# Two half-bank score slots and a two-step lag for the memory attentions that run inside the projection units

A Trainium2 kernel in raw Bass, reviewed for correctness before it was run.

## The reference

~~~python
import jax, jax.numpy as jnp
from jax import lax
import numpy as np
import math
D_MODEL = 1024
BATCH = 1
SEQ = 512
DEPTH = 2
N_A = DEPTH // 2
N_B = DEPTH - N_A
HEAD_DIM = 64
MEM_LEN = 256
N_MEM_HEADS = 4
MEM_WIDTH = N_MEM_HEADS * HEAD_DIM
MIX_WIDTH = D_MODEL - MEM_WIDTH
CONV_CH = MIX_WIDTH
CONV_WIDTH = 31
N_FOX_HEADS = MIX_WIDTH // HEAD_DIM
D_FF = 2816
FFN_CONV_WIDTH = 3
BLOCK_Q = 128
RMS_EPS = 1e-6
LN_EPS = 1e-5
def rmsnorm(x, g):
    xf = x.astype(jnp.float32)
    y = xf * lax.rsqrt(jnp.mean(xf * xf, axis=-1, keepdims=True) + RMS_EPS)
    return (y * g.astype(jnp.float32)).astype(x.dtype)
def layernorm(x, g, b):
    xf = x.astype(jnp.float32)
    mu = jnp.mean(xf, axis=-1, keepdims=True)
    var = jnp.mean(jnp.square(xf - mu), axis=-1, keepdims=True)
    y = (xf - mu) * lax.rsqrt(var + LN_EPS)
    return (y * g.astype(jnp.float32) + b.astype(jnp.float32)).astype(x.dtype)
def causal_dwconv(x, w, b):
    width, ch = w.shape
    y = lax.conv_general_dilated(
        x, w[:, None, :].astype(x.dtype), window_strides=(1,),
        padding=((width - 1, 0),), dimension_numbers=("NWC", "WIO", "NWC"),
        feature_group_count=ch)
    return y + b
def conformer_conv(u, b_glu, w_dw, b_dw, ln_g, ln_b):
    u = u + b_glu
    a, gate = jnp.split(u, 2, axis=-1)
    v = a * jax.nn.sigmoid(gate)
    v = causal_dwconv(v, w_dw, b_dw)
    v = layernorm(v, ln_g, ln_b)
    return jax.nn.silu(v)
def memory_attention(q, mem_k, mem_v):
    b, s, _ = q.shape
    qh = q.reshape(b, s, N_MEM_HEADS, HEAD_DIM)
    kh = mem_k.reshape(b, -1, N_MEM_HEADS, HEAD_DIM)
    vh = mem_v.reshape(b, -1, N_MEM_HEADS, HEAD_DIM)
    logits = jnp.einsum("bshd,bmhd->bhsm", qh, kh).astype(jnp.float32) * (HEAD_DIM ** -0.5)
    p = jax.nn.softmax(logits, axis=-1).astype(vh.dtype)
    o = jnp.einsum("bhsm,bmhd->bshd", p, vh)
    return o.reshape(b, s, MEM_WIDTH)
def forgetting_attention(q, k, v, cum_logf):
    b, s, h, dh = q.shape
    scale = dh ** -0.5
    outs = []
    for i in range(s // BLOCK_Q):
        q0 = i * BLOCK_Q
        kend = q0 + BLOCK_Q
        qb = q[:, q0:kend]
        kb = k[:, :kend]
        vb = v[:, :kend]
        logits = jnp.einsum("bqhd,bkhd->bhqk", qb, kb).astype(jnp.float32) * scale
        logits = logits + cum_logf[:, :, q0:kend, None] - cum_logf[:, :, None, :kend]
        qpos = q0 + jnp.arange(BLOCK_Q)
        kpos = jnp.arange(kend)
        logits = jnp.where(kpos[None, :] <= qpos[:, None], logits, -jnp.inf)
        p = jax.nn.softmax(logits, axis=-1).astype(vb.dtype)
        outs.append(jnp.einsum("bhqk,bkhd->bqhd", p, vb))
    return jnp.concatenate(outs, axis=1)
def conv_ffn(h, w_up, w_dw, b_dw, w_down):
    u = h @ w_up
    u = causal_dwconv(u, w_dw, b_dw)
    gate, val = jnp.split(u, 2, axis=-1)
    return (jax.nn.silu(gate) * val) @ w_down
def first_inputs(seed: int = 0) -> dict:
    key = jax.random.key(seed)
    ks = jax.random.split(key, 24)
    f32 = jnp.float32
    nrm = lambda k, shape, scale: jax.random.normal(k, shape, f32) * scale
    gain = lambda k, shape: 1.0 + 0.05 * jax.random.normal(k, shape, f32)
    d = D_MODEL
    return {
        "x": jax.random.normal(ks[0], (BATCH, SEQ, d), f32),
        "mem": jax.random.normal(ks[1], (BATCH, MEM_LEN, d), f32),
        "g_mix": gain(ks[2], (DEPTH, d)),
        "w_in_a": nrm(ks[3], (N_A, d, 2 * CONV_CH + MEM_WIDTH), d ** -0.5),
        "b_glu": nrm(ks[4], (N_A, 2 * CONV_CH), 0.02),
        "w_dw_a": nrm(ks[5], (N_A, CONV_WIDTH, CONV_CH), CONV_WIDTH ** -0.5),
        "b_dw_a": nrm(ks[6], (N_A, CONV_CH), 0.02),
        "ln_g": gain(ks[7], (N_A, CONV_CH)),
        "ln_b": nrm(ks[8], (N_A, CONV_CH), 0.02),
        "g_kv": gain(ks[9], (d,)),
        "w_kvf": nrm(ks[10], (d, 2 * MIX_WIDTH + N_FOX_HEADS), d ** -0.5),
        "b_f": 2.0 + 0.5 * jax.random.normal(ks[11], (N_FOX_HEADS,), f32),
        "w_in_b": nrm(ks[12], (N_B, d, MIX_WIDTH + MEM_WIDTH), d ** -0.5),
        "g_mem": gain(ks[13], (d,)),
        "w_mem_kv": nrm(ks[14], (DEPTH, d, 2 * MEM_WIDTH), d ** -0.5),
        "w_out": nrm(ks[15], (DEPTH, d, d), d ** -0.5),
        "g_ffn": gain(ks[16], (DEPTH, d)),
        "w_up": nrm(ks[17], (DEPTH, d, 2 * D_FF), d ** -0.5),
        "w_dw_f": nrm(ks[18], (DEPTH, FFN_CONV_WIDTH, 2 * D_FF), FFN_CONV_WIDTH ** -0.5),
        "b_dw_f": nrm(ks[19], (DEPTH, 2 * D_FF), 0.02),
        "w_down": nrm(ks[20], (DEPTH, D_FF, d), D_FF ** -0.5),
        "g_final": gain(ks[21], (d,)),
    }
def first_block(x, mem, g_mix, w_in_a, b_glu, w_dw_a, b_dw_a, ln_g, ln_b, g_kv, w_kvf, b_f,
              w_in_b, g_mem, w_mem_kv, w_out, g_ffn, w_up, w_dw_f, b_dw_f, w_down, g_final):
    bsz, seq, _ = x.shape
    mem_n = rmsnorm(mem, g_mem)
    k_sh = v_sh = cum_logf = None
    for l in range(DEPTH):
        h = rmsnorm(x, g_mix[l])
        mem_k, mem_v = jnp.split(mem_n @ w_mem_kv[l], 2, axis=-1)
        if l < N_A:
            p = h @ w_in_a[l]
            u, q_mem = p[..., :2 * CONV_CH], p[..., 2 * CONV_CH:]
            mix = conformer_conv(u, b_glu[l], w_dw_a[l], b_dw_a[l], ln_g[l], ln_b[l])
        else:
            if l == N_A:
                hk = rmsnorm(x, g_kv)
                kvf = hk @ w_kvf
                k_sh = kvf[..., :MIX_WIDTH].reshape(bsz, seq, N_FOX_HEADS, HEAD_DIM)
                v_sh = kvf[..., MIX_WIDTH:2 * MIX_WIDTH].reshape(bsz, seq, N_FOX_HEADS, HEAD_DIM)
                f_logit = (kvf[..., 2 * MIX_WIDTH:] + b_f).astype(jnp.float32)
                cum_logf = jnp.cumsum(jax.nn.log_sigmoid(f_logit), axis=1).transpose(0, 2, 1)
            p = h @ w_in_b[l - N_A]
            q, q_mem = p[..., :MIX_WIDTH], p[..., MIX_WIDTH:]
            q = q.reshape(bsz, seq, N_FOX_HEADS, HEAD_DIM)
            mix = forgetting_attention(q, k_sh, v_sh, cum_logf).reshape(bsz, seq, MIX_WIDTH)
        mem_o = memory_attention(q_mem, mem_k, mem_v)
        x = x + jnp.concatenate([mix, mem_o], axis=-1) @ w_out[l]
        x = x + conv_ffn(rmsnorm(x, g_ffn[l]), w_up[l], w_dw_f[l], b_dw_f[l], w_down[l])
    return rmsnorm(x, g_final)
GRID_W = 64
CHUNK = 128
Q_BLOCK = 128
D_A = D_MODEL // 2
H_A = 8
HD_A = D_A // H_A
D_B = D_MODEL // 2
H_B = D_B // HEAD_DIM
KV_HEADS = 2
Q_PER_KV = H_B // KV_HEADS
D_KV = KV_HEADS * HEAD_DIM
ROPE_AXIS_DIM = HEAD_DIM // 2
ROPE_THETA = 10000.0
EPS = 1e-6
SPLITS = (D_A, D_A, D_A, D_B, D_KV, D_KV, D_B)
D_IN = sum(SPLITS)
D_MIX = D_A + D_B
def rmsnorm_2(x, g):
    xf = x.astype(jnp.float32)
    y = xf * lax.rsqrt(jnp.mean(xf * xf, axis=-1, keepdims=True) + EPS)
    return (y * g.astype(jnp.float32)).astype(x.dtype)
def layernorm_2(x, g, b):
    xf = x.astype(jnp.float32)
    mu = jnp.mean(xf, axis=-1, keepdims=True)
    var = jnp.mean(jnp.square(xf - mu), axis=-1, keepdims=True)
    y = (xf - mu) * lax.rsqrt(var + EPS)
    return (y * g.astype(jnp.float32) + b.astype(jnp.float32)).astype(x.dtype)
def axial_rope_tables(seq_len):
    rows = seq_len // GRID_W
    row = jnp.broadcast_to(jnp.arange(rows, dtype=jnp.float32)[:, None], (rows, GRID_W)).reshape(-1)
    col = jnp.broadcast_to(jnp.arange(GRID_W, dtype=jnp.float32)[None, :], (rows, GRID_W)).reshape(-1)
    inv = ROPE_THETA ** (-jnp.arange(0, ROPE_AXIS_DIM, 2, dtype=jnp.float32) / ROPE_AXIS_DIM)
    ang_r = row[:, None] * inv[None, :]
    ang_c = col[:, None] * inv[None, :]
    return jnp.cos(ang_r), jnp.sin(ang_r), jnp.cos(ang_c), jnp.sin(ang_c)
def _rot_half(x, cos, sin):
    n = x.shape[-1] // 2
    c = cos[:, None, :].astype(x.dtype)
    s = sin[:, None, :].astype(x.dtype)
    x1, x2 = x[..., :n], x[..., n:]
    return jnp.concatenate([x1 * c - x2 * s, x2 * c + x1 * s], axis=-1)
def apply_axial_rope(x, tables):
    cr, sr, cc, sc = tables
    xr = _rot_half(x[..., :ROPE_AXIS_DIM], cr, sr)
    xc = _rot_half(x[..., ROPE_AXIS_DIM:], cc, sc)
    return jnp.concatenate([xr, xc], axis=-1)
def gmlp_group(u, v, ln_g, ln_b, ws, sb):
    b, s, _ = v.shape
    nc = s // CHUNK
    vn = layernorm_2(v, ln_g, ln_b).reshape(b, nc, CHUNK, H_A, HD_A)
    z = jnp.einsum('hij,bcjhd->bcihd', ws, vn) + sb.T[None, None, :, :, None]
    return u * z.reshape(b, s, D_A)
def gqa_axial_attention(q, k, v, qn_g, kn_g, tables):
    b, s, _ = q.shape
    q = rmsnorm_2(q.reshape(b, s, H_B, HEAD_DIM), qn_g)
    k = rmsnorm_2(k.reshape(b, s, KV_HEADS, HEAD_DIM), kn_g)
    v = v.reshape(b, s, KV_HEADS, HEAD_DIM)
    q = apply_axial_rope(q, tables)
    k = apply_axial_rope(k, tables)
    scale = HEAD_DIM ** -0.5
    nb = s // Q_BLOCK
    qb = q.reshape(b, nb, Q_BLOCK, KV_HEADS, Q_PER_KV, HEAD_DIM).transpose(1, 0, 2, 3, 4, 5)
    def attend(qblk):
        sc = jnp.einsum('bqkgd,bskd->bkgqs', qblk, k).astype(jnp.float32) * scale
        p = jax.nn.softmax(sc, axis=-1).astype(v.dtype)
        return jnp.einsum('bkgqs,bskd->bqkgd', p, v)
    o = lax.map(attend, qb)
    return o.transpose(1, 0, 2, 3, 4, 5).reshape(b, s, D_B)
def second_inputs(seed: int = 0) -> dict:
    key = jax.random.key(seed)
    ks = jax.random.split(key, 12)
    f32 = jnp.float32
    x = jax.random.normal(ks[0], (BATCH, SEQ, D_MODEL), f32)
    w_in = jax.random.normal(ks[1], (DEPTH, D_MODEL, D_IN), f32) * D_MODEL ** -0.5
    w_out = jax.random.normal(ks[2], (DEPTH, D_MIX, D_MODEL), f32) * D_MIX ** -0.5
    pre_g = 1.0 + 0.05 * jax.random.normal(ks[3], (DEPTH, D_MODEL), f32)
    post_g = 1.0 + 0.05 * jax.random.normal(ks[4], (DEPTH, D_MODEL), f32)
    ln_a_g = 1.0 + 0.05 * jax.random.normal(ks[5], (DEPTH, D_A), f32)
    ln_a_b = 0.02 * jax.random.normal(ks[6], (DEPTH, D_A), f32)
    spatial_w = jax.random.normal(ks[7], (DEPTH, H_A, CHUNK, CHUNK), f32) * CHUNK ** -0.5
    spatial_b = 1.0 + 0.05 * jax.random.normal(ks[8], (DEPTH, H_A, CHUNK), f32)
    q_norm_g = 1.0 + 0.05 * jax.random.normal(ks[9], (DEPTH, HEAD_DIM), f32)
    k_norm_g = 1.0 + 0.05 * jax.random.normal(ks[10], (DEPTH, HEAD_DIM), f32)
    return {"x": x, "w_in": w_in, "w_out": w_out, "pre_g": pre_g, "post_g": post_g,
            "ln_a_g": ln_a_g, "ln_a_b": ln_a_b, "spatial_w": spatial_w, "spatial_b": spatial_b,
            "q_norm_g": q_norm_g, "k_norm_g": k_norm_g}
def second_block(x, w_in, w_out, pre_g, post_g, ln_a_g, ln_a_b, spatial_w, spatial_b, q_norm_g, k_norm_g):
    seq_len = x.shape[1]
    tables = axial_rope_tables(seq_len)
    idx = list(np.cumsum(SPLITS)[:-1])
    for l in range(DEPTH):
        h = rmsnorm_2(x, pre_g[l])
        proj = jnp.einsum('bsd,de->bse', h, w_in[l])
        u_a, v_a, g_a, q, k, v, g_b = jnp.split(proj, idx, axis=-1)
        y_a = gmlp_group(u_a, v_a, ln_a_g[l], ln_a_b[l], spatial_w[l], spatial_b[l]) * jax.nn.silu(g_a)
        y_b = gqa_axial_attention(q, k, v, q_norm_g[l], k_norm_g[l], tables) * jax.nn.silu(g_b)
        y = jnp.concatenate([y_a, y_b], axis=-1)
        out = jnp.einsum('bse,ed->bsd', y, w_out[l])
        x = x + rmsnorm_2(out, post_g[l])
    return x
def setup_inputs(seed=0):
    out = dict(first_inputs(seed))
    for name, value in second_inputs(seed + 1).items():
        if name != "x":
            out[name + "_2"] = value
    return out
def reference(
    x, mem, g_mix, w_in_a, b_glu, w_dw_a, b_dw_a, ln_g, ln_b, g_kv, w_kvf, b_f, w_in_b, g_mem,
    w_mem_kv, w_out, g_ffn, w_up, w_dw_f, b_dw_f, w_down, g_final, w_in_2, w_out_2, pre_g_2,
    post_g_2, ln_a_g_2, ln_a_b_2, spatial_w_2, spatial_b_2, q_norm_g_2, k_norm_g_2,
):
    x = first_block(
        x, mem, g_mix, w_in_a, b_glu, w_dw_a, b_dw_a, ln_g, ln_b, g_kv, w_kvf, b_f, w_in_b,
        g_mem, w_mem_kv, w_out, g_ffn, w_up, w_dw_f, b_dw_f, w_down, g_final,
    )
    return second_block(
        x, w_in_2, w_out_2, pre_g_2, post_g_2, ln_a_g_2, ln_a_b_2, spatial_w_2, spatial_b_2,
        q_norm_g_2, k_norm_g_2,
    )
_drawn_inputs = setup_inputs
def setup_inputs(seed=0):
    import zlib
    import numpy as np
    out = dict(_drawn_inputs(seed))
    spreads = {}
    factors = {'ln_b': 2.724, 'g_mem': 6.029, 'ln_a_b_2': 3.948, 'q_norm_g_2': 8.0, 'k_norm_g_2': 8.0}
    for name, (base, spread) in spreads.items():
        noise = np.random.default_rng([zlib.crc32(name.encode()), seed]).standard_normal(out[name].shape)
        drawn = base * np.exp(spread * noise) if base else spread * noise
        out[name] = __import__('jax').numpy.asarray(drawn.astype(out[name].dtype))
    for name, factor in factors.items():
        out[name] = (out[name] * factor).astype(out[name].dtype)
    return out
~~~

## The kernel before

This version passed the check below.

Parts that the change does not touch are left out, as marked.

~~~python
from contextlib import ExitStack
import concourse.bass as bass
from concourse import mybir
P = 128
T = 512
TM = 256
D = 1024
KT = D // P
HD = 64
MIX = 768
MT = MIX // P
CW = 31
Q = 32
NQ = P // Q
PE_TAPS = (16, 16, 16, 16, 16, 24)
DVE_TAPS = tuple(CW - n for n in PE_TAPS)
ROOT_BITS = float(0x5F3759DF)
ROOT_SCALE = -1.0 / 8192
DFF = 2816
FT = DFF // P
QT = T // P
UNIT = KT * P
SLOTS = 4
LINE = 256
AHEAD = SLOTS - 1
N_FOX = 12
N_MEM = 4
N_GQA = 8
DA = 512
AT = DA // P
RMS_EPS = 1e-6
LN_EPS = 1e-5
EPS_2 = 1e-6
NEG = -1e30
UP_UNITS = 2 * FT
DOWN_PER_TILE = 3
DOWN_UNITS = DOWN_PER_TILE * KT
U_MEM0 = 0
U_QM0 = U_MEM0 + 4
U_GLU = U_QM0 + 2
U_MEM1 = U_GLU + 2 * MT
U_OUT0 = U_MEM1 + 4
U_UP0 = U_OUT0 + KT
U_DN0 = U_UP0 + UP_UNITS
U_B = U_DN0 + DOWN_UNITS
QM_UNIT, Q_UNIT, F_UNIT = 0, 2, 2 + MT
K_UNIT = (9, 10, 12, 14, 16, 18)
V_UNIT = (11, 13, 15, 17, 19, 20)
B_UNITS = F_UNIT + 1 + 2 * MT
U_OUT1 = U_B + B_UNITS
U_UP1 = U_OUT1 + KT
U_DN1 = U_UP1 + UP_UNITS
U_IN2 = U_DN1 + DOWN_UNITS
IN2_UNITS = DFF // P
ATT_FIRST = 9
STEP = 6
A_AT = [divmod(16 + 39 * i // 9, KT) for i in range(10)]
B_AT = [(3 + i, 4) for i in range(8)]
B_AT += [divmod(11 * KT + 40 * p // 3 + q, KT) for p in range(MT) for q in (0, 3, 6, 10)]
B_LATE = 7
L2_UNITS = IN2_UNITS + KT
UNITS = U_IN2 + 2 * L2_UNITS
def accs_before(u):
    n = u
    for first in (U_DN0, U_DN1):
        inside = min(max(u - first, 0), DOWN_UNITS)
        n -= inside - inside // DOWN_PER_TILE
    return n
PARAMS = {}
def _place_params():
    at = 0
    for name, n in (("g_mem", KT), ("g_mix0", KT), ("g_mix1", KT), ("b_glu", 2 * MT), ("w_dw_a", MT * CW),
                    ("b_dw_a", MT), ("ln_g", MT), ("ln_b", MT), ("g_kv", KT), ("b_f", 1), ("g_ffn0", KT),
                    ("g_ffn1", KT), ("w_dw_f0", 2 * FT * 3), ("w_dw_f1", 2 * FT * 3), ("b_dw_f0", 2 * FT),
                    ("b_dw_f1", 2 * FT), ("g_final", KT), ("pre_g0", KT), ("pre_g1", KT), ("post_g0", KT),
                    ("post_g1", KT), ("lna_g0", AT), ("lna_g1", AT), ("lna_b0", AT), ("lna_b1", AT),
                    ("qn0", 1), ("qn1", 1), ("kn0", 1), ("kn1", 1)):
        PARAMS[name] = at
        at += n
    return at
N_PARAMS = _place_params()
FIRST_PARAMS = 2 * KT
N_CONSTS = 3 * P + 2 + N_FOX + Q
HALF_TURN = [(p + 16) % Q for p in range(Q)]
# ... lines 85 to 96 left out
def two_blocks(nc, wstream, xT, memT, params, consts, rope, wsT, sbT, post_rows, out):
    f32, f32r, bf16 = mybir.dt.float32, mybir.dt.float32r, mybir.dt.bfloat16
    i32 = mybir.dt.int32
    ALU = mybir.AluOpType
    ACT = mybir.ActivationFunctionType
    AX = mybir.AxisListType
    MUL, ADD, SUB = ALU.mult, ALU.add, ALU.subtract
    ctx = ExitStack()
    with ctx:
        start = (nc.sbuf_base + 31) // 32 * 32
        cursor = [start]
        def put(name, shape, dt, at=None):
# ... lines 109 to 111 left out
            size = (size + 31) // 32 * 32
            where = cursor[0] if at is None else at
            if at is None:
                cursor[0] += size
            return nc.alloc_sbuf_tensor_at(name, shape, dt, offset=where)
# ... lines 117 to 137 left out
        k_hi = put("k_hi", [P, 2, T], f32r, mem_kv1_at)
        mem_kv1 = put("mem_kv1", [P, 4, TM], f32)
        sq_sum_fin = put("sq_sum_fin", [P, T], f32, mem_kv1_at)
        small = put("small", [P, 64], f32)
# ... lines 142 to 182 left out
        take = region()
        memx = take("memx", [P, KT, TM])
        mem_hi = take("mem_hi", [P, KT, TM], f32r)
        mem_lo = take("mem_lo", [P, KT, TM], f32r)
        squares_at = take.at()
        glu = take("glu", [P, MT, T + CW - 1])
        conv = take("conv", [P, MT, T])
        x_sq = put("x_sq", [P, KT, T], f32, squares_at)
        mem_sq = put("mem_sq", [P, KT, TM], f32, squares_at + KT * T * 4)
        assert squares_at + KT * (T + TM) * 4 <= take.at()
        qm0 = take("qm0", [P, 2, T])
        mem_kv0 = take("mem_kv0", [P, 4, TM])
        vm0 = take("vm0", [P, 2, TM])
        pt0_at = take.at()
        pt0 = [take(f"pt0_{i}", [P, 2, T]) for i in range(2)]
        part = [put(f"part{i}", [P, T], f32, pt0_at + i * T * 4) for i in range(NQ)]
        sqm_sum = take("sqm_sum", [P, TM])
        rstd_m = take("rstd_m", [P, TM])
        gate = [take(f"gate{i}", [P, T]) for i in range(2)]
        diag = [take(f"diag{i}", [P, max(PE_TAPS), Q]) for i in range(2)]
# ... lines 203 to 207 left out
        vf = take("vf", [P, QT, MIX])
        qm1 = take("qm1", [P, 2, T])
        vm1 = take("vm1", [P, 2, TM])
        pt1 = [[take(f"pt1_{n}_{i}", [P, QT, T]) for i in range(2)] for n in range(2)]
        fl = [take(f"fl{i}", [P, T]) for i in range(4)]
        gates = take("gates", [P, T], f32r)
# ... lines 214 to 239 left out
        pt_c = put("pt_c", [P, QT, QT, P], f32, pt_at)
        swap_c = [put(f"swap_c{i}", [P, 2, QT, P], f32, at)
                  for i, at in enumerate((pt_at + QT * T * 4, pt_at + 6 * T * 4, tok_at + 2 * T * 4, qk_at + 2 * T * 4,
                                          qk_at + 4 * T * 4))]
        def probs_of(batch):
            return prob_c[0] if batch % 2 == 0 else prob_c[1] if batch == 1 else prob_c[2]
        def swapped(batch, half):
            if batch % 2 == 0:
                return swap_c[half]
            return swap_c[4] if half else swap_c[2] if batch < 5 else swap_c[3]
        def o_sb(m):
            return pt2[m // QT][:, m % QT, :]
        banks = ctx.enter_context(nc.psum_tensor("banks", [P, 8, T], f32))
        two_banks = [banks[:, 2 * i:2 * i + 2, :] for i in range(4)]
        bank = [two_banks[i // 2][:, i % 2, :] for i in range(8)]
        acc = bank[0:2]
        b_stat, b_cast = bank[2], bank[3]
        b_s = [bank[0], bank[1], bank[4], bank[5]]
        b_vt = [bank[6], bank[7]]
        b_mix = bank[7]
        b_turn = [bank[7], bank[6]]
        b_key = bank[5]
        tight = ([two_banks[0], two_banks[2]], bank[6:8], bank[2:4])
        spaced = ([two_banks[1]], bank[4:6], bank[6:7])
        paired = ([two_banks[1], two_banks[2]], (), bank[6:7])
        b_part, b_fold = bank[4:8], bank[3]
        HEAD = (QT - 1) * P
        HEAD_BANKS = 6
        TURNED_LAST = QT - 1 + KT - HEAD_BANKS + 1
        LAST_BANKS = (bank[2], bank[3], bank[5], bank[6], bank[7])
        def turned_head(k):
            return bank[2 + k % HEAD_BANKS][:, 0:HEAD]
        def turned_last(k):
            n = len(LAST_BANKS)
            return LAST_BANKS[k % n][:, k // n * P:k // n * P + P]
        b_first = bank[2:6]
        b_second = [bank[6], bank[7], bank[0], bank[1]]
        g_post = qk[:, 0:2, :]
        def x_tokens(q, c):
            return x[:, QT * c:QT * c + QT, q * P:(q + 1) * P]
        def w_rows(w, slot, half):
            return w[slot][:].rearrange("p k c -> p (k c)")[:, half * T:(half + 1) * T]
        def sem(name):
            return ctx.enter_context(nc.semaphore(name))
        consts_in = sem("consts_in")
        gains_in = sem("gains_in")
        params_in = sem("params_in")
        ln_squared = sem("ln_squared")
        first_squared = sem("first_squared")
# ... lines 289 to 360 left out
        ya_ok = sem("ya_ok")
        o_down = sem("o_down")
        yb_ok = sem("yb_ok")
        xs_free = sem("xs_free")
# ... lines 365 to 375 left out
        def attention(name, heads, causal, q_of, k_of, v_of, pt, keys, gates, tile0, read, banks=tight):
            a = Attention()
            a.s, a.t, a.o = banks
            a.name, a.heads, a.causal, a.keys, a.gates, a.tile0 = name, heads, causal, keys, gates, tile0
            a.pts = pt
            a.q_of, a.k_of, a.v_of = q_of, k_of, v_of
            a.n = heads // 2 * QT
            a.i0 = sum(b.n for b in attentions)
            a.p0 = sum(b.heads // 2 for b in attentions)
            a.read, a.scale_rows, a.stacked = read, False, False
            attentions.append(a)
            return a
        def pt_of(a, p):
            return a.pts[(a.p0 + p) % len(a.pts)]
        def half(h):
            return slice(HD * (h % 2), HD * (h % 2) + HD)
        def mem_attention(name, qm, kv, vm, pt, read, banks=tight):
            return attention(
                name, N_MEM, False,
                lambda h, qt: qm[half(h), h // 2, qt * P:(qt + 1) * P],
                lambda h, nk: kv[half(h), h // 2, 0:nk],
                lambda h, kt: vm[:, kt, h * HD:(h + 1) * HD], pt, TM, None, MT, read, banks)
        (SP_A, SP_YA, SP_F0, SP_Q, SP_KV, SP_YF, SP_F1, SP_C0, SP_YC0, SP_C1, SP_C1_LAST, SP_YC1) = range(12)
        XF_A, XF_O0, XF_Q, XF_KV, XF_O1, XF_C = range(6)
        att_m0 = mem_attention("m0", qm0, mem_kv0, vm0, [pt0], lambda p: (o_down, p + 1), spaced)
        att_m1 = mem_attention("m1", qm1, mem_kv1, vm1, pt1, lambda p: (o_down, 2 + p + 1), spaced)
        att_f = attention(
            "fox", N_FOX, True,
            lambda h, qt: qf[half(h), h // 2, qt * P:(qt + 1) * P],
            lambda h, nk: kf[half(h), h // 2, 0:nk],
            lambda h, kt: vf[:, kt, h * HD:(h + 1) * HD], pt1, T, gates, 0,
            lambda p: (o_down, 4 + p + 1) if p < MT - 2 else (split_lo, KT * SP_YF + 2 + p + 1), spaced)
        att_g = [attention(
            f"gqa{l}", N_GQA, False,
            lambda h, qt: qk[half(h), h // 2, qt * P:(qt + 1) * P],
            lambda h, nk: qk[half(h), 4, 0:nk],
            lambda h, kt: vtok[:, kt, HD * (h % 2):HD * (h % 2) + HD], [], T, None, AT,
            lambda p, l=l: (yb_ok, AT * l + p + 1), paired) for l in range(2)]
        for a in att_g:
            a.scale_rows = True
            a.stacked = True
        def keys_of(a, qt):
            return (qt + 1) * P if a.causal else a.keys
        def steps_in(j):
            first = KT * (j - ATT_FIRST)
            return [(STEP * s - first, s) for s in range(att_g[0].n + 2) if 0 <= STEP * s - first < KT]
        def outputs_before(l):
            return 2 * att_g[0].p0 + 2 * (att_g[0].n // 2) * l
        def batch_turned(s):
            return s // 2 - 2 if s % 2 == 0 and s >= 4 else None
# ... lines 426 to 431 left out
        def b_block(i):
            return (att_m1, i) if i < att_m1.n else (att_f, i - att_m1.n)
        B_BLOCKS = att_m1.n + att_f.n
        def b_pair(i):
            p = (i - B_LATE) // QT
            if i < B_LATE or (i - B_LATE) % QT:
                return None
            return (att_m1, p) if p < 2 else (att_f, p - 2)
        def a_steps(j, k):
            return [i for i, at in enumerate(A_AT) if at == (j, k)]
        def b_steps(j, k):
            return [i for i, at in enumerate(B_AT) if at == (j, k)]
        def pair_ended(s):
            return (s - 5) // QT if s >= 5 and (s - 5) % QT == 0 else None
        NORMS = [("mem", KT, D, RMS_EPS), ("x", KT, D, RMS_EPS), ("ln", MT, MIX, LN_EPS), ("f0", KT, D, RMS_EPS),
# ... lines 447 to 451 left out
        for n, (name, tiles, _, _) in enumerate(NORMS):
            norm_at[name] = (n, count)
            count += tiles if name not in ("mem", "x", "ln") else 0
        STATS = ["mem", "x", "ln", "f0", "b", "f1", "fin", "pre0", "qk0", "ln0", "pre1", "qk1", "ln1"]
        stat_no = {name: i for i, name in enumerate(name for name in STATS if name != "pre0")}
        stat_no["pre0"] = stat_no["fin"]
        up_no = {name: i for i, name in enumerate(name for name in STATS if name not in ("pre0", "pre1"))}
        cast_no = {}
        count = 0
# ... lines 461 to 470 left out
        def _(sp):
# ... lines 472 to 507 left out
            for l in range(2):
                for batch in range(att_g[l].n // 2):
                    ahead = U_IN2 + l * L2_UNITS + ATT_FIRST + 2 * SLOTS - 1 + (3 * batch + 1) // 2
                    for u in range(loaded, min(ahead, UNITS)):
                        weights(u)
                    loaded = max(loaded, min(ahead, UNITS))
                    exchange(l, batch)
            for u in range(loaded, UNITS):
# ... lines 516 to 590 left out
        def _(act):
            A = nc.scalar.activation
# ... lines 593 to 633 left out
            def attend(a, hook):
                pairs = a.heads // 2
                for i in range(a.n + 5):
                    if 2 <= i <= a.n + 1:
                        odd_down(a, i - 2)
                    if i < a.n:
                        exponentials(a, i)
                    if i >= 8 and i % QT == 0 and i // QT - 2 < pairs:
                        hook(i // QT - 2)
            def exponentials(a, i):
# ... lines 644 to 660 left out
                for e in range(2):
                    n = 2 * (b % 2) + e
                    A(prob[b % 2][:, e, 0:nk], a.s[b % len(a.s)][:, e, 0:nk], ACT.Exp, bias=nmax[:, n:n + 1],
                      accum_out=rsum[:, n:n + 1]).then_inc(at_exp, 1)
            def odd_down(a, i):
                p, qt = i // QT, i % QT
                nt = keys_of(a, qt) // P
# ... lines 668 to 744 left out
            def mem_values_down(t):
                act.wait_ge(vt_up, VT_M0 + 2)
                values_down(VT_M0 + t, vm0[:, :, t * P:(t + 1) * P],
                            bank[5][:, t * TM:t * TM + TM].rearrange("p (k c) -> p k c", c=P))
            def parts_down(t):
                if t:
                    act.wait_ge(fold_up, NQ * t)
                for i in range(NQ):
                    act.wait_ge(part_up, NQ * t + i + 1)
                    A(part[i][:], b_part[i][:], ACT.Copy).then_inc(part_down, 1)
            def gate_sigmoid(t):
                act.wait_ge(acc_free, U_GLU + 2 * t + 2)
                A(gate[t % 2][:], gate[t % 2][:], ACT.Sigmoid, bias=col("b_glu", MT + t)).then_inc(gate_ok, 1)
            for j in range(2 * MT):
                high_for(U_GLU + j)
                if j == 1:
                    for t in range(2):
                        mem_values_down(t)
                if j == 2:
                    exponentials(att_m0, 0)
                if j >= 2 and j % 2 == 0:
                    gate_sigmoid(j // 2 - 1)
                if 7 <= j < 12:
                    parts_down(j - 7)
                for k in range(KT):
                    for i in a_steps(j, k):
                        if 0 < i < att_m0.n:
                            exponentials(att_m0, i)
                        if 1 <= i <= att_m0.n:
                            odd_down(att_m0, i - 1)
            gate_sigmoid(MT - 1)
            high_for(U_MEM1)
            for p in range(2):
                tile_free(XF_A, U_MEM1 - 1, p)
                act.wait_ge(o_down, p + 1)
                A(xs_hi[:, p, :], qm0[:, p, :], ACT.Copy).then_inc(split_hi, 1)
            high_for(U_MEM1 + 1)
            parts_down(MT - 1)
            act.wait_ge(ln_rows_up, 1)
            A(chan_sum[:], bank[2][:], ACT.Copy).then_inc(ln_rows_down, 1)
            high_for(U_MEM1 + 2)
            for t in range(MT):
                act.wait_ge(s_cent, t + 1)
                A(glu[:, t, 0:T], conv[:, t, :], ACT.Square).then_inc(ln_squared, 1)
            high_for(U_MEM1 + 3)
            act.wait_ge(ln_rows_up, 2)
            A(rstd_ln[:], bank[4][:], ACT.Copy).then_inc(ln_rows_down, 1)
            high_for(U_OUT0)
            for t in range(MT):
                if t < MT - 1:
                    act.wait_ge(s_norm, t + 1)
                else:
                    act.wait_ge(cast_down, cast_no["ln"] + 1)
                own.link(A(conv[:, t, :], conv[:, t, :], ACT.Silu, scale=col("ln_g", t), bias=col("ln_b", t)))
# ... lines 799 to 806 left out
            def y_high(k):
                tile_free(XF_KV, U_B + B_UNITS - 1, k)
                act.wait_ge(o_down, 2 + k + 1)
                src = qm1[:, k, :] if k < 2 else qf[:, k - 2, :]
                A(xs_hi[:, k, :], src, ACT.Copy).then_inc(split_hi, 1)
            def y_high_late(p):
# ... lines 813 to 815 left out
            for j in range(B_UNITS):
# ... lines 817 to 819 left out
                if j in (3, 4):
                    values_down(VT_M1 + j - 3, vm1[:, :, (j - 3) * P:(j - 2) * P],
                                b_mix[:, 0:TM].rearrange("p (k c) -> p k c", c=P))
                if j == F_UNIT + 1:
                    act.wait_ge(acc_free, accs_before(U_B) + F_UNIT + 1)
# ... lines 825 to 829 left out
                for k in range(KT):
                    for i in b_steps(j, k):
                        exponentials(*b_block(i))
                        if i:
                            odd_down(*b_block(i - 1))
                    if k == 3 and j - 1 in V_UNIT[:MT - 1]:
                        t = V_UNIT.index(j - 1)
# ... lines 837 to 841 left out
                    if j == B_UNITS - 1 and 2 <= k < 5:
                        y_high(k - 2)
            odd_down(*b_block(B_BLOCKS - 1))
            for k in range(3, KT - 2):
                y_high(k)
# ... lines 847 to 1013 left out
        def _(dve):
            V = nc.vector
# ... lines 1016 to 1110 left out
            def attend(a, hook):
                pairs = a.heads // 2
                for i in range(a.n + 5):
# ... lines 1114 to 1119 left out
                    if i >= 8 and i % QT == 0 and i // QT - 2 < pairs:
                        hook(i // QT - 2)
            def maxima(a, i):
                nk = keys_of(a, i % QT)
                b = a.i0 + i
# ... lines 1125 to 1134 left out
                else:
                    V.tensor_reduce(nmax[:, n:n + 2], scores_of, AX.X, ALU.max, negate=True).then_inc(at_max, 1)
            def inverses(a, i):
                b = a.i0 + i
                n = 2 * (b % 2)
# ... lines 1140 to 1142 left out
                V.reciprocal(rinv[:, n:n + 2], rsum[:, n:n + 2]).then_inc(at_inv, 1)
            def even_down(a, i):
                p, qt = i // QT, i % QT
                nt = keys_of(a, qt) // P
# ... lines 1147 to 1218 left out
            def mem_down(dst, j, first, src):
                dve.wait_ge(unit_used, first + j // 2 * 2 + 2)
                V.tensor_tensor(dst[:, j, :], src[:, j % 2 * TM:j % 2 * TM + TM], rstd_m[:], MUL).then_inc(acc_free, 1)
            dve.wait_ge(gains_in, 16)
            for k in range(KT):
# ... lines 1224 to 1237 left out
            V.tensor_reduce(sq_sum[:], x_sq[:].rearrange("p k t -> p t k"), AX.X, ADD).then_inc(first_summed, 1)
            spread("mem", rstd_m, TM)
            for j in range(4):
                mem_down(mem_kv0, j, U_MEM0, bank[4 + j // 2])
            invert("x")
            spread("x", rstd)
            for j in range(2):
                scaled(qm0[:, j, :], U_QM0 + j, factor=HD ** -0.5, bank=bank[2 + j])
            dve.wait_ge(params_in, 16)
            V.tensor_tensor(g_in[:], par[:, PARAMS["g_final"]:PARAMS["g_final"] + KT],
# ... lines 1248 to 1255 left out
                                       op0=ADD, op1=ADD).then_inc(conv_down, 1)
            def glu_product(t):
                dve.wait_ge(gate_ok, t + 1)
                V.scalar_tensor_tensor(out=glu[:, t, CW - 1:], in0=glu[:, t, CW - 1:], scalar=col("b_glu", t),
                                       in1=gate[t % 2][:], op0=ADD, op1=MUL).then_inc(glu_ok, 1)
                dve.wait_ge(glu_ok, t + 1)
            def conv_taps(t, first, end):
                even = {0: bank[7], 1: bank[7], 3: bank[2], 4: bank[2]}.get(t, chain[0])
                for tap in range(first, min(end, DVE_TAPS[t])):
                    c = (even, chain[1])[tap % 2][:]
                    window, weight = glu[:, t, tap:tap + T], col("w_dw_a", t * CW + tap)
                    if tap < 2:
                        own.did(V.tensor_scalar(c, window, weight, None, MUL))
                    else:
                        dve.wait_ge(dve_did, own.n - 1)
                        own.did(V.scalar_tensor_tensor(out=c, in0=window, scalar=weight, in1=c, op0=MUL, op1=ADD))
                    if tap == DVE_TAPS[t] - 1:
                        own.wait()
                        own.link(V.tensor_tensor(conv[:, t, :], even[:], chain[1][:], ADD))
            def mem_out_down(p):
                dve.wait_ge(at_o, 2 * p + 2)
                V.tensor_copy(qm0[:, p, :], att_m0.o[0][:]).then_inc(o_down, 1)
            for j in range(2 * MT):
                t = j // 2 - 1
                ahead = a_steps(j, 0) + a_steps(j, 1) if j in (2, 4) else []
                for i in ahead:
                    maxima(att_m0, i)
                    if i == 0:
                        inverses(att_m0, 0)
                        maxima(att_m0, 1)
                        even_down(att_m0, 0)
                if j >= 2 and j % 2 == 0:
                    own.wait()
                    glu_product(t)
                for k in range(KT):
                    at = KT * (j % 2) + k
                    for i in a_steps(j, k):
                        if 1 < i < att_m0.n and i not in ahead:
                            maxima(att_m0, i)
                        if 1 < i <= att_m0.n:
                            even_down(att_m0, i - 1)
                        if 1 < i < att_m0.n:
                            inverses(att_m0, i)
                        p = pair_ended(i)
                        if p is not None:
                            mem_out_down(p)
                    if t >= 0:
                        conv_taps(t, at, at + 1)
                    if (j, k) == (2, 2):
                        inverses(att_m0, 1)
                if 8 <= j < 12:
                    conv_finish(j - 8)
                scaled(glu[:, j // 2, CW - 1:] if j % 2 == 0 else gate[j // 2 % 2][:], U_GLU + j,
                       bank=bank[6] if j == 2 else None)
            glu_product(MT - 1)
            own.wait()
            conv_taps(MT - 1, 0, 5)
            conv_finish(MT - 2)
            conv_taps(MT - 1, 5, DVE_TAPS[MT - 1])
            conv_finish(MT - 1)
            layer_norm("ln", (0,), conv, MT, bank[2], Q)
            for p in range(2):
                dve.wait_ge(split_hi, KT * SP_YA + p + 1)
                V.tensor_tensor(xs_lo[:, p, :], qm0[:, p, :], xs_hi[:, p, :].bitcast(f32), SUB).then_inc(split_lo, 1)
            for j in range(4):
                mem_down(mem_kv1, j, U_MEM1, acc[j // 2])
            invert("ln")
            dve.wait_ge(cast_up, cast_no["ln"] + 1)
            for t in range(MT + 2):
                if t < MT:
                    ins = V.tensor_tensor(conv[:, t, :], conv[:, t, :], cast_bank("ln")[:], MUL)
                    ins.then_inc(s_norm if t < MT - 1 else cast_down, 1)
                if t >= 2:
                    dve.wait_ge(split_hi, KT * SP_YA + t + 1)
# ... lines 1330 to 1351 left out
            def out_down(a, p):
                dve.wait_ge(at_o, 2 * (a.p0 + p) + 2)
                dst = qm1[:, p, :] if a is att_m1 else qf[:, p, :]
                V.tensor_copy(dst, a.o[0][:]).then_inc(o_down, 1)
            def y_low(k):
                dve.wait_ge(split_hi, KT * SP_YF + k + 1)
                src = qm1[:, k, :] if k < 2 else qf[:, k - 2, :] if k < KT - 2 else att_f.o[0][:]
                V.tensor_tensor(xs_lo[:, k, :], src, xs_hi[:, k, :].bitcast(f32), SUB).then_inc(split_lo, 1)
            for j in range(B_UNITS):
                if j == F_UNIT + 2:
                    gate_logs()
                for k in range(KT):
                    for i in b_steps(j, k):
                        maxima(*b_block(i))
                        if j == F_UNIT + 2:
                            gate_sums()
                        late = b_pair(i)
                        if i and late is None:
                            even_down(*b_block(i - 1))
                        inverses(*b_block(i))
                        if late is not None:
                            even_down(*b_block(i - 1))
                            if late != (att_f, MT - 2):
                                out_down(*late)
# ... lines 1376 to 1382 left out
                if j < Q_UNIT:
                    scaled(qm1[:, j, :], u, factor=HD ** -0.5)
                elif j < F_UNIT:
                    scaled(qf[:, j - Q_UNIT, :], u, factor=HD ** -0.5)
# ... lines 1387 to 1395 left out
                if j == F_UNIT - 1:
                    kv_low(KT - 1)
            even_down(*b_block(B_BLOCKS - 1))
            for k in range(3, KT):
                y_low(k)
# ... lines 1401 to 1610 left out
        def _(pe):
            MM = nc.tensor.matmul
# ... lines 1613 to 1616 left out
            def unit(u, a, hi=xs_hi, lo=xs_lo, width=T, first=None, hook=None, g=0, first_sem=None, lead=0,
# ... lines 1618 to 1623 left out
                for k in range(KT):
# ... lines 1625 to 1627 left out
                    if first is not None:
                        pe.wait_ge(split_lo if first_sem is None else first_sem, first + min(k + lead, KT - 1) + 1)
                    last = products((acc[a % 2] if dst is None else dst)[:, 0:width], slot, k, hi[:, k, :], lo[:, k, :], k == 0, k == KT - 1)
                    if freed is not None and k < KT - 1:
# ... lines 1632 to 1759 left out
            def scores(a, i):
# ... lines 1761 to 1772 left out
                for e in range(2):
                    h = 2 * p + e
                    last = MM(dst[:, e, 0:nk], a.q_of(h, qt), a.k_of(h, nk), start=True, stop=not a.causal)
                    if not a.causal:
                        last.then_inc(at_s, 1)
                if a.causal:
# ... lines 1779 to 1783 left out
            def transposes(a, i):
                b = a.i0 + i
                for e in range(2):
# ... lines 1787 to 1792 left out
                    last.then_inc(at_t, 1)
            def output(a, p):
                n = a.p0 + p
                pe.wait_ge(at_pt_even, a.i0 + QT * (p + 1))
# ... lines 1797 to 1810 left out
            def attend(a):
                scores(a, 0)
                scores(a, 1)
                for i in range(a.n):
# ... lines 1815 to 1817 left out
                    if i and i % QT == 0:
                        output(a, i // QT - 1)
                output(a, a.heads // 2 - 1)
            def ffn(l, up, dn, name, no):
                a0 = accs_before(up)
# ... lines 1823 to 1865 left out
            def mem_unit(u, dst, first=None, before=()):
                pe.wait_ge(unit_lo, u + 1)
                for k in range(KT):
                    for at, step in before:
                        if at == k:
                            step()
                    if first is not None:
                        pe.wait_ge(memsplit_lo, k + 1)
                    last = products(dst, u % SLOTS, k, mem_hi[:, k, :], mem_lo[:, k, :], k == 0, k == KT - 1)
                last.then_inc(unit_used, 1)
            def first_unit():
                u, dst = U_MEM0, half_bank(bank[4], 0)
                pe.wait_ge(unit_hi, u + 1)
                for k in range(KT):
                    pe.wait_ge(memsplit_hi, k + 1)
                    MM(dst, w_hi[u % SLOTS][:, k, :], mem_hi[:, k, :], start=k == 0, stop=False)
                    pe.wait_ge(memsplit_lo, k + 1)
                    MM(dst, w_hi[u % SLOTS][:, k, :], mem_lo[:, k, :], start=False, stop=False)
                pe.wait_ge(unit_lo, u + 1)
                for k in range(KT):
                    last = MM(dst, w_lo[u % SLOTS][:, k, :], mem_hi[:, k, :], start=False, stop=k == KT - 1)
                last.then_inc(unit_used, 1)
            def half_bank(b, j):
                return b[:, j % 2 * TM:j % 2 * TM + TM]
            def a_step(i):
                if i < att_m0.n:
                    if i == 0:
                        pe.wait_ge(acc_free, U_GLU)
                    scores(att_m0, i)
                p = pair_ended(i)
                if p is not None:
                    output(att_m0, p)
                if i == 1:
                    pe.wait_ge(vt_down, VT_M0 + 2)
                if 1 <= i <= att_m0.n:
                    transposes(att_m0, i - 1)
            def ln_rows(dst, src, tiles):
                for t in tiles:
                    rows = slice(Q * (t % NQ), Q * (t % NQ) + Q)
                    last = MM(dst[rows, :], ones[:, 0:Q], src(t), start=t < NQ, stop=t + NQ >= MT)
                return last
            def ln_sums(first, end):
                pe.wait_ge(conv_down, end)
                return ln_rows(bank[2], lambda t: conv[:, t, :], range(first, end))
            def ln_total():
                pe.wait_ge(ln_rows_down, 1)
                MM(bank[2][:], ones, chan_sum[:], start=True, stop=True).then_inc(sum_up, 1)
            def ln_squares(first, end):
                pe.wait_ge(ln_squared, end)
                return ln_rows(bank[4], lambda t: glu[:, t, 0:T], range(first, end))
            def ln_stat():
                pe.wait_ge(ln_rows_down, 2)
                pe.wait_ge(stat_inv, stat_no["ln"])
                for q in range(QT):
                    last = MM(b_mix[:, q:q + 1], rstd_ln[:, q * P:(q + 1) * P], ones[:, 0:1], start=True, stop=True)
                last.then_inc(stat_up, 1)
            OUT0_BANK = (bank[2], bank[3], acc[0], acc[1])
            def out0_part(m, first, end):
                u = U_OUT0 + m
                if first == 0:
# ... lines 1926 to 1931 left out
            def mem_values_up(t):
                pe.wait_ge(acc_free, U_QM0)
                values_up(VT_M0 + t, mem_kv0[:, 2 + t, :], 2)
            def first_stat(name, *where):
                pe.wait_ge(consts_in, 16)
# ... lines 1937 to 1943 left out
            for j in range(2 * MT):
                before = [(k, lambda i=i: a_step(i)) for k in range(KT) for i in a_steps(j, k)]
                if j == 0:
                    before.append((7, lambda: stat("x")))
# ... lines 1948 to 1956 left out
                if j == 6:
                    pe.wait_ge(at_pt_even, att_m0.n)
                    pe.wait_ge(at_pt_odd, att_m0.n)
                    pe.wait_ge(o_down, 2)
                if 6 <= j < 11:
                    conv_parts(j - 6)
# ... lines 1963 to 1989 left out
            def b_step(i):
                if i < B_BLOCKS:
                    a, n = b_block(i)
                    if a is att_m1 and n == 0:
                        pe.wait_ge(acc_free, accs_before(U_B) + Q_UNIT)
                    if a is att_f and n == 0:
                        pe.wait_ge(f_done, 2)
                        pe.wait_ge(consts_b, 3)
                    if a is att_f and n % QT == 0:
                        pe.wait_ge(acc_free, accs_before(U_B) + K_UNIT[n // QT] + 1)
                    scores(a, n)
                late = b_pair(i)
                if late is not None and late != (att_f, MT - 2):
                    b_output(*late)
                if i:
                    transposes(*b_block(i - 1))
            def b_output(a, p):
                pe.wait_ge(vt_down, VT_M1 + 2 if a is att_m1 else VT_F + p + 1)
                output(a, p)
            def fox_values(t):
                pe.wait_ge(acc_free, accs_before(U_B) + V_UNIT[t] + 1)
                values_up(VT_F + t, vst[t % 2], QT)
            for j in range(B_UNITS):
# ... lines 2013 to 2019 left out
                if j in (2, 3):
                    values_up(VT_M1 + j - 2, mem_kv1[:, j, :], 2)
            two_units(U_OUT1, accs_before(U_OUT1), KT * SP_YF, before=[
                (0, lambda: b_step(B_BLOCKS)), (1, lambda: b_output(att_f, MT - 2)),
# ... lines 2024 to 2027 left out
            for l in range(2):
# ... lines 2029 to 2044 left out
                HEADS_AT = {
# ... lines 2046 to 2160 left out
def _stream(a):
# ... lines 2162 to 2164 left out
    f = np.tile(np.concatenate([kvf[:, 2 * MIX:], np.zeros((D, P // 4 - N_FOX), kvf.dtype)], 1), 4)
# ... lines 2166 to 2189 left out
def _params(a):
# ... lines 2191 to 2199 left out
    for l in range(2):
# ... lines 2201 to 2208 left out
        put(f"qn{l}", np.tile(a["q_norm_g_2"][l], 2))
        put(f"kn{l}", np.tile(a["k_norm_g_2"][l], 2))
# ... lines 2211 to 2218 left out
    put("b_f", np.tile(np.concatenate([a["b_f"], np.zeros(P // 4 - N_FOX, np.float32)]), 4))
    return cols
def _consts():
# ... lines 2222 to 2231 left out
    c[:, 3 * P + 2 + N_FOX:] = np.tile(np.eye(Q), (NQ, 1))
# ... lines 2233 to 2241 left out
def kernel(**inputs):
# ... lines 2243 to 2259 left out
    aps = {k: nc.dram_tensor(k, v.shape, mybir.dt.from_np(v.dtype), kind="ExternalInput").ap()
           for k, v in arrays.items()}
    out = nc.dram_tensor("out", (P, QT, 2, T), mybir.dt.float32, kind="ExternalOutput").ap()
# ... lines 2263 to 2266 left out
~~~

## The change

The memory attentions need only 256 key columns per head, so a score pair fills half of banks 2 and 3. The change splits that pair of banks into two score slots, so that the scores of one block can be issued before the previous block's exponentials have drained. In the first layer the transposes and copies trail the scores by two steps instead of one. `A_AT` gets an eleventh step to hold the longer tail, and the `ahead` steps on VectorE go away. The aim is to stop TensorE waiting for the maximum, exponential and inverse chain between projection matmuls.

~~~diff
--- before.py
+++ after.py
@@ -53,9 +53,9 @@
 U_IN2 = U_DN1 + DOWN_UNITS
 IN2_UNITS = DFF // P
 ATT_FIRST = 9
 STEP = 6
-A_AT = [divmod(16 + 39 * i // 9, KT) for i in range(10)]
+A_AT = [divmod(16 + 39 * i // 10, KT) for i in range(11)]
 B_AT = [(3 + i, 4) for i in range(8)]
 B_AT += [divmod(11 * KT + 40 * p // 3 + q, KT) for p in range(MT) for q in (0, 3, 6, 10)]
 B_LATE = 7
 L2_UNITS = IN2_UNITS + KT
@@ -260,8 +260,9 @@
         b_turn = [bank[7], bank[6]]
         b_key = bank[5]
         tight = ([two_banks[0], two_banks[2]], bank[6:8], bank[2:4])
         spaced = ([two_banks[1]], bank[4:6], bank[6:7])
+        halved = ([two_banks[1][:, :, 0:TM], two_banks[1][:, :, TM:T]], bank[4:6], bank[6:7])
         paired = ([two_banks[1], two_banks[2]], (), bank[6:7])
         b_part, b_fold = bank[4:8], bank[3]
         HEAD = (QT - 1) * P
         HEAD_BANKS = 6
@@ -396,10 +397,10 @@
                 lambda h, nk: kv[half(h), h // 2, 0:nk],
                 lambda h, kt: vm[:, kt, h * HD:(h + 1) * HD], pt, TM, None, MT, read, banks)
         (SP_A, SP_YA, SP_F0, SP_Q, SP_KV, SP_YF, SP_F1, SP_C0, SP_YC0, SP_C1, SP_C1_LAST, SP_YC1) = range(12)
         XF_A, XF_O0, XF_Q, XF_KV, XF_O1, XF_C = range(6)
-        att_m0 = mem_attention("m0", qm0, mem_kv0, vm0, [pt0], lambda p: (o_down, p + 1), spaced)
-        att_m1 = mem_attention("m1", qm1, mem_kv1, vm1, pt1, lambda p: (o_down, 2 + p + 1), spaced)
+        att_m0 = mem_attention("m0", qm0, mem_kv0, vm0, [pt0], lambda p: (o_down, p + 1), halved)
+        att_m1 = mem_attention("m1", qm1, mem_kv1, vm1, pt1, lambda p: (o_down, 2 + p + 1), halved)
         att_f = attention(
             "fox", N_FOX, True,
             lambda h, qt: qf[half(h), h // 2, qt * P:(qt + 1) * P],
             lambda h, nk: kf[half(h), h // 2, 0:nk],
@@ -769,10 +770,10 @@
                 for k in range(KT):
                     for i in a_steps(j, k):
                         if 0 < i < att_m0.n:
                             exponentials(att_m0, i)
-                        if 1 <= i <= att_m0.n:
-                            odd_down(att_m0, i - 1)
+                        if 2 <= i <= att_m0.n + 1:
+                            odd_down(att_m0, i - 2)
             gate_sigmoid(MT - 1)
             high_for(U_MEM1)
             for p in range(2):
                 tile_free(XF_A, U_MEM1 - 1, p)
@@ -1276,34 +1277,27 @@
                 dve.wait_ge(at_o, 2 * p + 2)
                 V.tensor_copy(qm0[:, p, :], att_m0.o[0][:]).then_inc(o_down, 1)
             for j in range(2 * MT):
                 t = j // 2 - 1
-                ahead = a_steps(j, 0) + a_steps(j, 1) if j in (2, 4) else []
-                for i in ahead:
-                    maxima(att_m0, i)
-                    if i == 0:
-                        inverses(att_m0, 0)
-                        maxima(att_m0, 1)
-                        even_down(att_m0, 0)
+                if j == 2:
+                    maxima(att_m0, 0)
+                    inverses(att_m0, 0)
                 if j >= 2 and j % 2 == 0:
                     own.wait()
                     glu_product(t)
                 for k in range(KT):
                     at = KT * (j % 2) + k
                     for i in a_steps(j, k):
-                        if 1 < i < att_m0.n and i not in ahead:
+                        if 0 < i < att_m0.n:
                             maxima(att_m0, i)
-                        if 1 < i <= att_m0.n:
-                            even_down(att_m0, i - 1)
-                        if 1 < i < att_m0.n:
+                        if 2 <= i <= att_m0.n + 1:
+                            even_down(att_m0, i - 2)
+                        if 0 < i < att_m0.n:
                             inverses(att_m0, i)
-                        p = pair_ended(i)
-                        if p is not None:
-                            mem_out_down(p)
+                        if i in (QT + 2, 2 * QT + 2):
+                            mem_out_down(i // QT - 1)
                     if t >= 0:
                         conv_taps(t, at, at + 1)
-                    if (j, k) == (2, 2):
-                        inverses(att_m0, 1)
                 if 8 <= j < 12:
                     conv_finish(j - 8)
                 scaled(glu[:, j // 2, CW - 1:] if j % 2 == 0 else gate[j // 2 % 2][:], U_GLU + j,
                        bank=bank[6] if j == 2 else None)
@@ -1891,15 +1885,14 @@
                 if i < att_m0.n:
                     if i == 0:
                         pe.wait_ge(acc_free, U_GLU)
                     scores(att_m0, i)
-                p = pair_ended(i)
-                if p is not None:
-                    output(att_m0, p)
-                if i == 1:
+                if i in (QT + 2, 2 * QT + 2):
+                    output(att_m0, i // QT - 1)
+                if i == 2:
                     pe.wait_ge(vt_down, VT_M0 + 2)
-                if 1 <= i <= att_m0.n:
-                    transposes(att_m0, i - 1)
+                if 2 <= i <= att_m0.n + 1:
+                    transposes(att_m0, i - 2)
             def ln_rows(dst, src, tiles):
                 for t in tiles:
                     rows = slice(Q * (t % NQ), Q * (t % NQ) + Q)
                     last = MM(dst[rows, :], ones[:, 0:Q], src(t), start=t < NQ, stop=t + NQ >= MT)
~~~

## The check

The check is the build for the chip, then a run in the instruction-level simulator with its race detector on. The run must end, and the outputs must be finite and agree with the reference within bounds. The ways it can end:

A. it passes
B. a data race: two accesses to the same memory (SBUF, PSUM or DRAM) that nothing orders, a PSUM bank conflict among them
C. a semaphore race: a wait that different increments can meet, or an increment or clear that is not ordered with a wait and can change what the wait sees
D. deadlock or hang: instructions wait on each other for ever, whether the build finds the cycle, the simulator stops, or the run times out
E. NaN or inf turns up in an output or on the way
F. wrong values: finite, but they differ from the reference by more than the check allows
G. a read of memory that was never written or still holds another tile's data, or an access out of bounds
H. the build refuses the kernel: no space, an operand or instruction that the hardware rules do not allow, or a check of the builder such as low-precision accumulation
I. the chip stops the program with an error

## The review, before the run

**Least trusted place: the score slots.** The new line is `halved = ([two_banks[1][:, :, 0:TM], two_banks[1][:, :, TM:T]], ...)`. `two_banks[1]` is banks 2 and 3, and the index `e` picks the bank. Slot 0 is columns 0–255 of both banks and slot 1 is columns 256–511 of the same two banks. The slots share no bytes, but they share both banks on all 128 partitions.

- Writer: TensorE, `MM(dst[:, e, 0:nk], ...)` in `scores`.
- Readers: VectorE `tensor_reduce` in `maxima`, then ScalarE `A(prob..., a.s[b % len(a.s)]..., ACT.Exp)`.
- Order: the guard in `scores` is not shown. The slot index is `b % len(a.s)`, so the guard presumably waits for the exponentials of block `b - len(a.s)`. With one slot that was block `b-1`. With two it is `b-2`, which is the purpose of the change.

With numbers, `A_AT` becomes (2,0), (2,3), (2,7), (3,3) and so on. At (2,3) TensorE issues `scores(1)` into columns 256–511. `maxima(0)` and `exponentials(0)` may still be reading columns 0–255 of the same banks.

No other edge closes this. `transposes(0)` now comes at step 2, after `scores(2)`. The accumulator hand-back (`acc_free`) reaches TensorE only through earlier drained units. In general `scores(i)` is unordered with `maxima(i-1)` and `exponentials(i-1)`.

The Trainium skill's PSUM page says a TensorE write and a ScalarE or VectorE access to one bank and quadrant collide even at disjoint columns. Synchronisation must therefore go by bank. The rest of the kernel follows that rule. `mem_down` waits `first + j // 2 * 2 + 2`, so both halves are written before either is read. `mem_values_down` waits `vt_up, VT_M0 + 2` even for t = 0.

`att_m1` gets `halved` too. `b_step(i)` issues `scores(i)` before `transposes(i-1)`, so the same pair is unordered there.

**Second doubt: `prob[b % 2]`.** Before, ScalarE ran `odd_down(i-2)` one step ahead of `exponentials(i)`, and VectorE ran `even_down(i-2)` before `maxima(i)`. The first implied that `transposes(i-2)` had finished reading the slot. Now `exponentials(i)` precedes `odd_down(i-2)`, and `maxima(i)` precedes `even_down(i-2)`. Safety rests on an explicit wait among the hidden lines of `exponentials`. If there is none, this is also a data race.

**Checked and sound**
- ScalarE read against VectorE read: `inverses(i)` needs the exponentials of block i and precedes `maxima(i+1)`, so these two readers do not meet in a bank.
- `nmax`, `rsum`: `inverses(i-2)` precedes `maxima(i)`.
- Transpose banks 4 and 5: `vt_down` is awaited at i == 2, just before the first `transposes(0)`. Reuse comes one step after the copies.
- Counts: n = 8. Transposes run at steps 2–9, outputs at 6 and 10, and `i // QT - 1` gives 0 and 1. `even_down(3)` and `odd_down(3)` run at step 5, ahead of `output(0)`. Block 7 is copied at step 9, ahead of `output(1)`.
- `pt0`: `output(0)` still precedes `transposes(4)` on TensorE, as before.
- Tail: step 10 is (6,7), the same place as the old last step. The `o_down, 2` wait at j == 6 and the later use of `part` over `pt0` still hold.
- Deadlock: `scores(i)`, `maxima(i)`, `exponentials(i)`, `inverses(i)` form no cycle with `transposes(i-2)`, which needs the inverses from step i-2 and nothing from step i.
- Fox after `att_m1`: one slot again, so its first scores should wait for every earlier exponential.
- Numerics and shapes: 256 columns per head match `TM`, and the arithmetic does not change.

A pass needs the guard in `scores` to cover block `b-1` after all, or a detector that compares bytes only. The two existing whole-bank waits suggest that bank conflicts count.

A 13%, B 76%, C 2%, D 4%, E 1%, F 2%, G 1%, H 1%, I 0%

Forecast: B

## The result

The version failed with a data race.

~~~text
PsumBankConflict: PSUM bank conflict (core 0): DVE READ(banks) and the earlier PE WRITE(banks) both use PSUM bank 2, partitions 0-31, and nothing orders them: the earlier instruction is PE instruction #220 and engine DVE is only synchronized with PE instructions through #210. Two engines may not access one 2048-byte PSUM bank within the same 32-partition quadrant at the same time, reads included and whether or not their bytes overlap (here partitions 0-127 on PE and 0-127 on DVE): the bank is one single-ported RAM per partition and the hardware does not arbitrate. On trn2 the NEFF runs to completion and NRT reports TRAINIUM_NC_ERROR_TYPE_PSUM_COLLISION (NRT_EXEC_COMPLETED_WITH_ERR, code 1004), a colliding read can return corrupted data and a colliding Activation or DVE write is mostly dropped; measured for every pairing of a PE write, an Activation read or write and a DVE read or write in one block, clean across quadrants and across banks. Order the two with a semaphore wait, or put them on different banks. (neuron-cc's scheduler fences such pairs, in a pass concourse does not run; Tile serializes the accesses to each PSUM bank.)
Prior Instruction I-5941 :  PE Matmult out=[dt.float32@banks_set+1280:[[4096, 128], [1, 256]]] in=[dt.float32@mem_kv0_106_set:[[1024, 64], [1, 256]], dt.float32@qm0_105_set+128:[[1024, 64], [1, 128]]] start_tensor_calc=True stop_tensor_calc=True tile_size=(64, 128) tile_position=(0, 0)  update:S[at_s]++1
Current Instruction I-3107 : DVE TensorReduce wait:S[at_s]>=2 out=[dt.float32@nmax_82_set:[[4, 128], [1, 2]]] in=[dt.float32@banks_set+1024:[[4096, 128], [512, 2], [1, 256]]] op=AluOpType.max axis=AxisListType.X negate=True  update:S[at_max]++1
~~~

## The repair

A later version passed the same check. Against the failing version:

~~~diff
--- before.py
+++ after.py
@@ -255,19 +255,18 @@
         acc = bank[0:2]
         b_stat, b_cast = bank[2], bank[3]
         b_s = [bank[0], bank[1], bank[4], bank[5]]
         b_vt = [bank[6], bank[7]]
         b_mix = bank[7]
         b_turn = [bank[7], bank[6]]
         b_key = bank[5]
         tight = ([two_banks[0], two_banks[2]], bank[6:8], bank[2:4])
         spaced = ([two_banks[1]], bank[4:6], bank[6:7])
-        halved = ([two_banks[1][:, :, 0:TM], two_banks[1][:, :, TM:T]], bank[4:6], bank[6:7])
         paired = ([two_banks[1], two_banks[2]], (), bank[6:7])
         b_part, b_fold = bank[4:8], bank[3]
         HEAD = (QT - 1) * P
         HEAD_BANKS = 6
         TURNED_LAST = QT - 1 + KT - HEAD_BANKS + 1
         LAST_BANKS = (bank[2], bank[3], bank[5], bank[6], bank[7])
         def turned_head(k):
             return bank[2 + k % HEAD_BANKS][:, 0:HEAD]
         def turned_last(k):
@@ -392,20 +391,20 @@
             return slice(HD * (h % 2), HD * (h % 2) + HD)
         def mem_attention(name, qm, kv, vm, pt, read, banks=tight):
             return attention(
                 name, N_MEM, False,
                 lambda h, qt: qm[half(h), h // 2, qt * P:(qt + 1) * P],
                 lambda h, nk: kv[half(h), h // 2, 0:nk],
                 lambda h, kt: vm[:, kt, h * HD:(h + 1) * HD], pt, TM, None, MT, read, banks)
         (SP_A, SP_YA, SP_F0, SP_Q, SP_KV, SP_YF, SP_F1, SP_C0, SP_YC0, SP_C1, SP_C1_LAST, SP_YC1) = range(12)
         XF_A, XF_O0, XF_Q, XF_KV, XF_O1, XF_C = range(6)
-        att_m0 = mem_attention("m0", qm0, mem_kv0, vm0, [pt0], lambda p: (o_down, p + 1), halved)
-        att_m1 = mem_attention("m1", qm1, mem_kv1, vm1, pt1, lambda p: (o_down, 2 + p + 1), halved)
+        att_m0 = mem_attention("m0", qm0, mem_kv0, vm0, [pt0], lambda p: (o_down, p + 1), spaced)
+        att_m1 = mem_attention("m1", qm1, mem_kv1, vm1, pt1, lambda p: (o_down, 2 + p + 1), spaced)
         att_f = attention(
             "fox", N_FOX, True,
             lambda h, qt: qf[half(h), h // 2, qt * P:(qt + 1) * P],
             lambda h, nk: kf[half(h), h // 2, 0:nk],
             lambda h, kt: vf[:, kt, h * HD:(h + 1) * HD], pt1, T, gates, 0,
             lambda p: (o_down, 4 + p + 1) if p < MT - 2 else (split_lo, KT * SP_YF + 2 + p + 1), spaced)
         att_g = [attention(
             f"gqa{l}", N_GQA, False,
             lambda h, qt: qk[half(h), h // 2, qt * P:(qt + 1) * P],
~~~

## Which parts matter

Each of these was run through the same check:

- only the part of the repair at lines 401 to 402 (from `att_m0 = mem_attention("m0", qm0, mem_kv0, vm0, [pt0], lambda p: (o_do`) of the failing version: passed the check

## Why

**The fault.** The new line `halved = ([two_banks[1][:, :, 0:TM], two_banks[1][:, :, TM:T]], bank[4:6], bank[6:7])` makes two score slots out of columns of one bank pair. `two_banks[1]` is banks 2 and 3. Its middle index picks the bank (`dst[:, e, 0:nk]`), so each slot lies in both banks and the two slots differ only in columns. The changed `att_m0` and `att_m1` lines put it to use.

**The addresses in the message.** A partition of `banks` has 8 × 512 = 4096 elements.

- The PE matmul writes `banks_set+1280`. Since 1280 = 2 × 512 + 256, that is bank 2, columns 256–511: slot 1 with e = 0. Its operand `qm0_105_set+128` is query tile 1 on 64 partitions, so this is the first matmul of `scores(att_m0, 1)`.
- The DVE reduce reads `banks_set+1024` with `[512, 2], [1, 256]`: columns 0–255 of banks 2 and 3, which is slot 0. It waits `S[at_s]>=2`. Each block raises `at_s` twice and `att_m0` is the first attention, so this is `maxima(att_m0, 0)`.

No byte is shared. Bank 2 is shared on every partition.

**The order of events.** `A_AT` puts step 0 at (2,0) and step 1 at (2,3). TensorE issues `scores(0)`, then the products for k = 0, 1, 2, then `scores(1)`. VectorE's `maxima(0)` waits for `scores(0)` to complete, and that wait says nothing about later TensorE work.

With one slot, `scores(1)` writes the same slot that block 0 occupies and must wait for its readers. With two slots that wait moves back to block `b-2`, which does not exist for block 1.

The message agrees: DVE is ordered after PE #210 and the conflict is #220. If `products` issues three matmuls per k, as `first_unit` does, #210 is the last score of block 0 and the nine products fill #211–219.

**The repair.** Its working lines give `spaced` back to `att_m0` and `att_m1`. With one slot, `len(a.s)` is 1 and `scores(i)` again waits for block i−1, whose exponentials follow its maximum. That is a real ordering, so it is a cure and does not merely silence the check. The run with only lines 401 to 402 passed, so deleting the `halved` definition is tidying of an unused name.

The eleven-step `A_AT`, the two-step lag, the moved outputs and the removed `ahead` steps all remain in the passing version. They are not the cause.

**Not settled.**
- The guard in `scores` is not printed. Its form is inferred from the message and from the passing run.
- Both attentions were reverted together, so no run shows whether `halved` would also fail in `att_m1`. `b_step` issues `scores(a, n)` before `transposes(*b_block(i - 1))`, so the same fault is expected there (not run).
- Two slots on separate banks were not run.

## On a chip

Yes, it can do harm: the Trainium skill's PSUM page reports that a TensorE write and a VectorE read in one bank and quadrant raise a collision even at disjoint columns, with status 1004 and mostly wrong data for the reader. Here that could be a wrong maximum feeding the exponentials, which the division by the row sum cancels unless the maximum is far off. The exponentials' own read of block 0, which nothing printed orders with `scores(1)` either, could return wrong scores, and those would not cancel. Whether the two would overlap in time on a given run depends on the gap of a few matmuls before `scores(1)`, which nothing shown measures.

## The review in hindsight

The forecast was right and named the pair the tool reported: `scores(1)` at (2,3) into columns 256–511 against `maxima(0)` on columns 0–255. The deciding step was to decode `two_banks[1][:, :, 0:TM]` as a column split of two shared banks. Asking what orders `scores(i)` with block i−1 once the slot guard reaches back to block i−2 then left no edge.

The second doubt, over `prob[b % 2]`, was left open because the body of `exponentials` is not printed. The run of lines 401 to 402 settles it. That version keeps the two-step lag, and there no printed edge puts `exponentials(i)` after `transposes(i-2)`, since TensorE issues `scores(i)` first. The detector passed it, so the ordering must come from the lines left out.

## What to carry to other kernels

When a PSUM buffer is split into more slots, count the slots in banks and not in bytes: two slots in the same bank and quadrant still need every access by one engine ordered against every access by another. When a guard depends on the number of slots, work out which block it waits for after the change, and check that the blocks no longer covered lie in other banks. The Trainium skill's PSUM page gives the rule as guarding by bank and quadrant, not by address.
